# A change to a kernel

A Trainium2 kernel in raw Bass. Each change is traced through the code before it is run; then its result is given, and at the end why.

## The inputs

From the reference program:

~~~python
D_MODEL = 1024
BATCH = 1
SEQ = 512
DEPTH = 2
CTX_LEN = 256
GRID_W = 64
HEAD_DIM = 64
ROPE_BASE = 10000.0
EPS = 1e-6
NEG_INF = -1e30
GDN_HEADS = D_MODEL // 128
GDN_DIM = 64
GDN_CHUNK = 64
SHORT_CONV = 3
DIFF_HEADS = D_MODEL // 256
DIFF_DIM = 64
DIFF_VDIM = 2 * DIFF_DIM
Q_BLOCK = 128
SWA_HEADS = D_MODEL // 128
SWA_KV_HEADS = 2
SWA_GROUP = SWA_HEADS // SWA_KV_HEADS
SWA_WINDOW = 128
SWA_BLOCK = 128
HY_CH = D_MODEL // 2
HY_ORDER = 2
HY_BANDS = 16
HY_EMB = 1 + 2 * HY_BANDS
HY_HID = 64
HY_MIN_DECAY = math.log(1e-2) / 1.5
HY_MAX_DECAY = math.log(1e-2) / 0.3
D_FF = ((8 * D_MODEL // 3 + 127) // 128) * 128
FFN_CONV = 3
N_MOD = 6
AB_SPLITS = (3 * GDN_HEADS * GDN_DIM, GDN_HEADS * GDN_DIM, 2 * GDN_HEADS, 2 * GDN_HEADS,
             DIFF_HEADS * 2 * DIFF_DIM, DIFF_HEADS * 2 * DIFF_DIM, DIFF_HEADS * DIFF_VDIM)
AB_OUT = GDN_HEADS * GDN_DIM + DIFF_HEADS * DIFF_VDIM
CD_OUT = SWA_HEADS * HEAD_DIM + HY_CH
~~~

The reference program's inputs, by name, type and shape:

~~~text
x: float32 [1, 512, 1024]
c: float32 [1, 1024]
ctx: float32 [1, 256, 1024]
c_ctx: float32 [1024]
w_mod: float32 [2, 1024, 6144]
b_mod: float32 [2, 6144]
norm_g: float32 [2, 4, 1024]
ffn_w_up: float32 [2, 1024, 5632]
ffn_conv: float32 [2, 3, 5632]
ffn_w_down: float32 [2, 2816, 1024]
ab_w_in: float32 [1, 1024, 3616]
ab_w_out: float32 [1, 1024, 1024]
gdn_conv: float32 [1, 3, 1536]
gdn_a_log: float32 [1, 2, 8]
gdn_dt_bias: float32 [1, 2, 8]
gdn_norm_g: float32 [1, 64]
diff_lambda: float32 [1, 4, 64]
diff_norm_g: float32 [1, 128]
cd_w_in: float32 [1, 1024, 2304]
cd_w_out: float32 [1, 1024, 1024]
swa_sink: float32 [1, 8]
hy_conv: float32 [1, 3, 1536]
hy_w1: float32 [1, 33, 64]
hy_b1: float32 [1, 64]
hy_w2: float32 [1, 64, 64]
hy_b2: float32 [1, 64]
hy_w3: float32 [1, 64, 2048]
hy_freq: float32 [1, 2, 64]
hy_bias: float32 [1, 2, 512]
~~~

## The kernel

This version passes the check below. Parts that the changes do not touch are left out, as marked.

~~~python
import math
from contextlib import ExitStack
import numpy as np
import concourse.bass as bass
from concourse import mybir
F32 = mybir.dt.float32
ALU = mybir.AluOpType
ACT = mybir.ActivationFunctionType
AX = mybir.AxisListType
D = 1024
KT = D // 128
N_X, N_Z = 512, 256
N_ALL = N_X + N_Z
TX, TZ = N_X // 128, N_Z // 128
TT = TX + TZ
D_FF = 2816
FT = D_FF // 128
EPS = 1e-6
HEAD = 64
# ... lines 20 to 23 left out
CX, CZ = N_X // CHUNK, N_Z // CHUNK
# ... lines 25 to 64 left out
    both = lambda a: np.tile(a, (2, 1))
    two = lambda fwd, bwd: both(np.concatenate([fwd, bwd], axis=1))
# ... lines 67 to 105 left out
        self.at = 0
        self.mem = ctx.enter_context(nc.sbuf_tensor("mem", [128, 53200], F32))
        self.ps = ctx.enter_context(nc.psum_tensor("banks", [128, 8, 512], F32))
# ... lines 109 to 117 left out
        self.stat = self.room(256)
# ... lines 119 to 121 left out
        self.small = self.room(12 * 96 + 16)
# ... lines 123 to 166 left out
    def link(ins):
        count[0] += 1
        ins.then_inc(sem, 1)
        eng.wait_ge(sem, count[0])
# ... lines 171 to 179 left out
    def sem(name):
        c.spent.append(c.nc.alloc_semaphore(f"{name}_{n}"))
        return c.spent[-1]
# ... lines 183 to 185 left out
def load_inputs(c):
    nc, a = c.nc, c.a
    st, sem = stage(c)
# ... lines 189 to 198 left out
    with st, nc.Block() as block:
        table_in, rows_in, x_in, z_in = sem("table_in"), sem("rows_in"), sem("x_in"), sem("z_in")
        turned, columns = sem("turned"), sem("columns")
# ... lines 202 to 221 left out
        def _(pe):
            pe.wait_ge(table_in, 16)
            pe.wait_ge(rows_in, 16 * n_rows)
            for j, n in enumerate(sizes):
                last = nc.tensor.transpose(c.ps[:, j, 0:n], rows[0:n, j, :], c.tab["ident"][0:n, 0:n])
                last.then_inc(turned, 1)
        @block.vector
        def _(dve):
            for j, n in enumerate(sizes):
                dve.wait_ge(turned, j + 1)
# ... lines 232 to 249 left out
        self.mod, self.bias = c.arena[:, o:o + 1536], c.arena[:, o + 1536:o + 3072]
# ... lines 251 to 280 left out
    st, sem = stage(c)
# ... lines 282 to 305 left out
def spread_modulation(c, l):
    nc = c.nc
    st, sem = stage(c)
# ... lines 309 to 311 left out
    with st, nc.Block() as block:
        gate_rows, turned, columns = sem("gate_rows"), sem("turned"), sem("columns")
        gate, spread_dve, spread_act, act_chain = sem("gate"), sem("spread_dve"), sem("spread_act"), sem("act_chain")
        @block.tensor
        def _(pe):
# ... lines 317 to 323 left out
            last.then_inc(turned, 1)
# ... lines 325 to 338 left out
        def _(dve):
# ... lines 340 to 344 left out
            dve.wait_ge(turned, 1)
# ... lines 346 to 361 left out
        def _(act):
            link = chain(act, act_chain)
            if l == 0:
                for t in range(TT):
                    link(nc.scalar.activation(c.arena[:, 0:D], token_tile(c, t), ACT.Square,
                                              accum_out=norm_squares(c)[:, t:t + 1]))
            for n in range(4):
                w, r = n // 2, n % 2
                act.wait_ge(gate, n + 1)
                for g in range(2, 4):
                    nc.scalar.activation(c.gates[:, w, r, 256 * g:256 * g + 256],
                                         c.ps[:, 4 * (n % 2) + g, 0:256], ACT.Copy).then_inc(spread_act, 1)
# ... lines 374 to 377 left out
def norm_to_features(c, m, tiles):
    nc = c.nc
    st, sem = stage(c)
    y = c.arena[:, D:3 * D].rearrange("p (b d) -> p b d", b=2)
    rstd = c.stat[:, 0:TT]
    ht = ht_view(c)
    with st, nc.Block() as block:
        act_chain, stats, scaled = sem("act_chain"), sem("stats"), sem("scaled")
        turned, act_out, dve_out = sem("turned"), sem("act_out"), sem("dve_out")
        @block.scalar
        def _(act):
# ... lines 389 to 391 left out
            nc.scalar.activation(rstd[:, 0:n], rstd[:, 0:n], ACT.Exp, scale=-0.5).then_inc(stats, 1)
            for t in tiles:
                act.wait_ge(turned, 2 * t + 1)
                r = int(t >= TX)
                for k in range(4):
                    nc.scalar.activation(ht[:, k, t * 128:(t + 1) * 128], c.ps[:, (t % 4) * 2, k * 128:(k + 1) * 128],
                                         ACT.Identity, scale=c.coef[:, m, 0, r, k:k + 1],
                                         bias=c.coef[:, m, 1, r, k:k + 1]).then_inc(act_out, 1)
        @block.vector
        def _(dve):
            dve.wait_ge(stats, 1)
            for i in range(len(tiles) + 1):
                if i < len(tiles):
                    if i >= 2:
                        dve.wait_ge(turned, 2 * (i - 1))
                    nc.vector.tensor_scalar(y[:, i % 2, :], token_tile(c, tiles[i]), rstd[:, i:i + 1], None,
                                            ALU.mult).then_inc(scaled, 1)
                if i:
                    t = tiles[i - 1]
                    r = int(t >= TX)
                    dve.wait_ge(turned, 2 * i)
# ... lines 413 to 418 left out
        def _(pe):
            for t in tiles:
# ... lines 421 to 424 left out
                for k in range(KT):
                    last = nc.tensor.transpose(c.ps[:, (t % 4) * 2 + k // 4, (k % 4) * 128:(k % 4 + 1) * 128],
                                               y[:, t % 2, k * 128:(k + 1) * 128], c.tab["ident"])
                    if k % 4 == 3:
                        last.then_inc(turned, 1)
# ... lines 430 to 435 left out
        both = chunks(w)
# ... lines 437 to 456 left out
def project_features(c, name, n_tiles, dst, kind, z=N_Z, taps=None, cols=256, ahead=RING):
    nc = c.nc
    st, sem = stage(c)
    lo, _ = c.range_of[name]
    ht = ht_view(c)
    per = cols // 128
# ... lines 463 to 467 left out
    with st, nc.Block() as block:
        product, drained, done, last_out = sem("product"), sem("drained"), sem("done"), sem("last_out")
        rotated, dve_chain = sem("rotated"), sem("dve_chain")
# ... lines 471 to 501 left out
        def _(act):
# ... lines 503 to 505 left out
            for n in range(n_tiles):
                act.wait_ge(product, n + 1)
                px, pz = c.ps[:, 2 * (n % slots), :], c.ps[:, 2 * (n % slots) + 1, 0:z]
                if kind == "rope":
                    if n >= 2:
                        act.wait_ge(done, n - 1)
                    nc.scalar.activation(raw[:, n % 2, :], px, ACT.Copy).then_inc(drained, 1)
                elif conv:
                    nc.scalar.activation(dst[:, n, 0:N_X], px, ACT.Identity, scale=taps(1, n)).then_inc(drained, 1)
                else:
                    nc.scalar.activation(dst[:, n, 0:N_X], px, ACT.Silu if kind == "silu" else ACT.Copy)\
                        .then_inc(drained, 1)
                if z:
                    if conv:
                        nc.scalar.activation(dst[:, n, N_X:N_X + z], pz, ACT.Identity,
                                             scale=taps(1, n)).then_inc(drained, 1)
                    else:
                        nc.scalar.activation(dst[:, n, N_X:N_X + z], pz, ACT.Silu if kind == "silu" else ACT.Copy)\
# ... lines 524 to 529 left out
        def _(dve):
            link = chain(dve, dve_chain)
            for n in range(n_tiles):
# ... lines 533 to 539 left out
                elif conv:
# ... lines 541 to 543 left out
def convolve(c, link, y, px, pz, z, tap):
    v = c.nc.vector
    parts = [(y[:, 0:N_X], px, N_X)] + ([(y[:, N_X:N_X + z], pz, z)] if z else [])
    for out, src, n in parts:
        step = v.scalar_tensor_tensor(out[:, 1:n], src[:, 0:n - 1], tap(0), out[:, 1:n], ALU.mult, ALU.add)
        if n == parts[-1][2]:
            link(step)
    for out, src, n in parts:
        step = v.scalar_tensor_tensor(out[:, 0:n - 1], src[:, 1:n], tap(2), out[:, 0:n - 1], ALU.mult, ALU.add)
    return step
def project_tokens(c, name, src, k_tiles, loads_per, cols, tiles, dst, mod_layer=None, squares=False):
    nc = c.nc
    st, sem = stage(c)
# ... lines 557 to 561 left out
    units = [(j, t) for j in range(n_chunks) for t in tiles]
    m = Modulation(c, mod_layer)
    assert not side or m.LOADS == len(units) // 2
    with st, nc.Block() as block:
        product, act_out, dve_out = sem("product"), sem("act_out"), sem("dve_out")
        mod_in, mod_used, mod_drained, rows_in = sem("mod_in"), sem("mod_used"), sem("mod_drained"), sem("rows_in")
        act_chain = sem("act_chain")
# ... lines 569 to 600 left out
        def _(act):
            link = chain(act, act_chain)
            junk = c.small[:, 512:512 + cols]
            if side:
                m.load_rows(act, rows_in)
            def square(n):
                j, t = units[n]
                act.wait_ge(dve_out if n % 2 else act_out, n // 2 + 1)
                link(nc.scalar.activation(junk, dst(t, j), ACT.Square,
                                          accum_out=branch_squares(c, n_chunks)[:, t, j:j + 1]))
            for n, (j, t) in enumerate(units):
                if n % 2 == 0:
                    act.wait_ge(product, n + 1)
                    nc.scalar.activation(dst(t, j), c.ps[:, n % n_banks, 0:cols], ACT.Copy).then_inc(act_out, 1)
# ... lines 615 to 628 left out
                    dve.wait_ge(mod_used, 4 * (part + 1))
                    m.drain(part, 6 + part % 2).then_inc(mod_drained, 1)
def outc(c):
    return c.arena[:, 0:KT * N_ALL].rearrange("p (k t) -> p k t", k=KT)
def diff_buffers(c):
    o = KT * N_ALL
    qk = c.arena[:, o:o + 8 * N_ALL].rearrange("p (k t) -> p k t", k=8)
    v = c.arena[:, o + 8 * N_ALL:o + 8 * N_ALL + TT * 512].rearrange("p (t e) -> p t e", t=TT)
    return qk, v, o + 8 * N_ALL + TT * 512
def lambda_value(c):
    nc, a = c.nc, c.a
    st, sem = stage(c)
    lam = c.small[:, 0:256].rearrange("p (u d) -> p u d", u=4)
    prod = c.small[:, 256:384].rearrange("p (u d) -> p u d", u=2)
    dots = c.stat[:, 200:202]
    with st, nc.Block() as block:
        rows_in, multiplied, summed, exps, link_sem = (sem(n) for n in ("rows_in", "multiplied", "summed", "exps", "link"))
        @block.sync
        def _(sp):
            sp.dma_start(lam, a["diff_lambda"][0].partition_broadcast(128)).then_inc(rows_in, 16)
            sp.dma_start(c.stat[:, 204:205], a["diff_norm_g"][0].unsqueeze(1)).then_inc(rows_in, 16)
        @block.vector
        def _(dve):
            link = chain(dve, link_sem)
            dve.wait_ge(rows_in, 32)
            link(nc.vector.tensor_tensor(prod, lam[:, 0:4:2, :], lam[:, 1:4:2, :], ALU.mult))
            nc.vector.tensor_reduce(dots, prod, AX.X, ALU.add).then_inc(summed, 1)
            dve.wait_ge(exps, 1)
            link(nc.vector.tensor_tensor(c.stat[:, 203:204], dots[:, 1:2], dots[:, 0:1], ALU.subtract))
            link(nc.vector.tensor_scalar(c.stat[:, 203:204], c.stat[:, 203:204], -LAM_INIT, None, ALU.add))
            link(nc.vector.tensor_scalar(c.stat[:, 204:205], c.stat[:, 204:205], 1.0 - LAM_INIT, None, ALU.mult))
        @block.scalar
        def _(act):
            act.wait_ge(summed, 1)
            nc.scalar.activation(dots, dots, ACT.Exp).then_inc(exps, 1)
def diff_attention(c):
    nc = c.nc
    st, sem = stage(c)
    qk, v, o = diff_buffers(c)
    out = outc(c)
    prob = c.arena[:, o:o + 6 * N_ALL].rearrange("p (b s m) -> p b s m", b=3, s=2)
    o += 6 * N_ALL
# ... lines 671 to 688 stand in the diff
        def keys(u):
# ... lines 690 to 705 stand in the diff
                    pe.wait_ge(turned_sb, u)
                for m in keys(u):
                    last = nc.tensor.transpose(turn[:, m * 128:(m + 1) * 128],
                                               prob[:, u % 3, 0, m * 128:(m + 1) * 128], c.tab["ident"])
                last.then_inc(turned_ps, 1)
            def values(u):
                pe.wait_ge(turned_sb, u + 1)
                if u >= 2:
# ... lines 714 to 729 stand in the diff
                pe.wait_ge(normed, h + 1)
                if h >= 2:
                    pe.wait_ge(written, h - 1)
                for t in range(TT):
                    last = nc.tensor.transpose(flat[:, (h % 2) * 1024 + t * 128:(h % 2) * 1024 + (t + 1) * 128],
                                               by_unit[:, h * TT + t, :], c.tab["ident"])
                last.then_inc(back, 1)
        @block.scalar
        def _(act):
            link = chain(act, act_chain)
            def exps(u, s):
                first = units[u][2]
# ... lines 742 to 753 stand in the diff
                    if u >= 2:
                        act.wait_ge(valued, u - 1)
# ... lines 756 to 772 stand in the diff
                                     scale=c.stat[:, 204:205]).then_inc(written, 1)
        @block.vector
        def _(dve):
# ... lines 776 to 805 stand in the diff
                                        .to_broadcast([128, TT, 128]), ALU.mult).then_inc(normed, 1)
def gdn_buffers(c):
    o = KT * N_ALL
    qkv = c.arena[:, o:o + 12 * N_ALL].rearrange("p (k t) -> p k t", k=12)
    gate = c.arena[:, o + 12 * N_ALL:o + 16 * N_ALL].rearrange("p (k t) -> p k t", k=4)
    return qkv, gate, o + 16 * N_ALL
SMALL = ("g", "beta", "gc", "exp_gc", "exp_tail", "exp_last", "beta_exp_gc", "work")
def small(c, name):
    i = SMALL.index(name)
    return c.small[:, 96 * i:96 * i + 96]
def chunk_of(step, direction):
    if step < CZ:
        return N_X + CHUNK * (step if direction == 0 else CZ - 1 - step)
    return CHUNK * (step - CZ if direction == 0 else CX - 1 - (step - CZ))
def gdn_gates(c):
    nc, a = c.nc, c.a
    st, sem = stage(c)
    lo, _ = c.range_of["gdn_gates"]
    ht = ht_view(c)
    ba = gdn_buffers(c)[1][0:32, 0, :]
    raw = c.arena[:, c.arena_size - 192:].rearrange("p (s v) -> p s v", v=8)
    va = c.arena[:, c.arena_size - 400:c.arena_size - 384]
    rates = va[:, 0:16].rearrange("p (v s) -> p v s", v=2)
    by_head = c.arena[:, c.arena_size - 384:c.arena_size - 352].rearrange("p (i s) -> p i s", i=2)
    s24 = lambda n: small(c, n).rearrange("p (s v) -> p s v", v=4)
    by_dir = lambda ap, d: ap.rearrange("p (s u v) -> p s u v", u=2, v=4)[:, :, d, :]
    with st, nc.Block() as block:
        consts_in, product, drained, picked, summed = (sem(n) for n in ("consts_in", "product", "drained", "picked", "summed"))
        act_step, dve_step, rates_in = sem("act_step"), sem("dve_step"), sem("rates_in")
        @block.sync
        def _(sp):
            for i, name in enumerate(("gdn_a_log", "gdn_dt_bias")):
                sp.dma_start(by_head[:, i, :], a[name][0].rearrange("u h -> (u h)").partition_broadcast(128))\
                    .then_inc(consts_in, 16)
            c.issue(sp, "gdn_gates", lambda j: (product, 1))
        @block.tensor
        def _(pe):
            c.arrived(pe, lo)
            w = c.slot(lo, KT, 32)
            for x, n, bank in ((0, N_X, 0), (N_X, N_Z, 1)):
                for k in range(KT):
# ... lines 847 to 859 left out
            for r in range(2):
                nc.tensor.matmul(c.ps[:, 3 + r, 0:48], c.tab["tri2"][:, r * 128:(r + 1) * 128], by_dir(small(c, "g"), r),
                                 start=True, stop=True)
            nc.tensor.matmul(c.ps[:, 5, 0:96], c.tab["heads"], small(c, "g"), start=True, stop=True).then_inc(summed, 1)
        @block.vector
        def _(dve):
# ... lines 866 to 873 left out
            for hh in range(2):
                half = slice(64 * hh, 64 * hh + 64)
# ... lines 876 to 886 left out
            link(v.reciprocal(s24("beta"), s24("beta")))
# ... lines 888 to 890 left out
            g4 = small(c, "g").rearrange("p (s u v) -> p s u v", u=2, v=4)
# ... lines 892 to 894 left out
            for r in range(2):
                link(v.tensor_copy(by_dir(small(c, "gc"), r), c.ps[:, 3 + r, 0:48].rearrange("p (s v) -> p s v", v=4)))
            link(v.tensor_copy(small(c, "exp_last"), c.ps[:, 5, 0:96]))
            link(v.tensor_tensor(small(c, "exp_tail"), small(c, "exp_last"), small(c, "gc"), ALU.subtract))
            dve.wait_ge(act_step, 7)
            link(v.tensor_tensor(small(c, "beta_exp_gc"), small(c, "beta"), small(c, "exp_gc"), ALU.mult))
        @block.scalar
        def _(act):
            link = chain(act, act_step)
            act.wait_ge(dve_step, 1)
            link(nc.scalar.activation(s24("beta"), raw[:, :, 0:4], ACT.Exp, scale=-1.0))
            act.wait_ge(dve_step, 4)
            link(nc.scalar.activation(s24("work"), s24("work"), ACT.Exp))
            link(nc.scalar.activation(rates[:, 0, :], rates[:, 0, :], ACT.Exp))
            link(nc.scalar.activation(s24("work"), s24("work"), ACT.Ln, bias=1.0))
            act.wait_ge(dve_step, 14)
            nc.scalar.activation(small(c, "exp_gc"), small(c, "gc"), ACT.Exp).then_inc(act_step, 1)
            nc.scalar.activation(small(c, "exp_last"), small(c, "exp_last"), ACT.Exp).then_inc(act_step, 1)
            nc.scalar.activation(small(c, "exp_tail"), small(c, "exp_tail"), ACT.Exp).then_inc(act_step, 1)
def head_norm(c, buf, tiles, n_sum, extra, finish, sq, root):
    nc = c.nc
    st, sem = stage(c)
    sq, root = (ap.rearrange("p (b t) -> p b t", t=N_ALL) for ap in (sq, root))
    flat = c.ps.rearrange("p b n -> p (b n)")
    with st, nc.Block() as block:
        squared, summed, logged, rooted, dve_chain = \
            (sem(n) for n in ("squared", "summed", "logged", "rooted", "dve_chain"))
# ... lines 922 to 932 left out
        def _(act):
            def square(n):
                if n < len(tiles):
                    if n >= 2:
                        act.wait_ge(summed, n - 1)
                    nc.scalar.activation(sq[:, n % 2, :], buf[:, tiles[n], :], ACT.Square).then_inc(squared, 1)
            square(0)
            for n in range(len(tiles)):
                square(n + 1)
                act.wait_ge(summed, n + 1)
                nc.scalar.activation(root[:, n, :], flat[:, (n % 4) * 1024:(n % 4) * 1024 + N_ALL],
                                     ACT.Ln, bias=EPS, scale=1.0 / n_sum).then_inc(logged, 1)
            for n in range(len(tiles)):
                act.wait_ge(logged, n + 1)
                nc.scalar.activation(root[:, n, :], root[:, n, :], ACT.Exp, bias=extra(n),
                                     scale=-0.5).then_inc(rooted, 1)
        @block.vector
        def _(dve):
            link = chain(dve, dve_chain)
            for n in range(len(tiles)):
                dve.wait_ge(rooted, n + 1)
# ... lines 954 to 965 left out
def chunk_products(c):
    nc = c.nc
    st, sem = stage(c)
# ... lines 969 to 971 left out
    bank = lambda g, what: c.ps[:, 4 * (g % 2) + what, :]
    groups = N_ALL // 128
    q_and_k = qkv.rearrange("p (u k) t -> p k u t", u=3)[:, :, 0:2]
    def place(copy, g, what, cross):
        for chunk in range(2):
            hh = 1 - chunk if cross else chunk
            t = slice(128 * g + 64 * chunk, 128 * g + 64 * chunk + 64)
            src = bank(g, what)[64 * chunk:64 * chunk + 64, :].rearrange("p (v h e) -> p v h e", v=4, h=2)[:, :, hh]
            last = copy((k_rows, v)[what][64 * hh:64 * hh + 64, :, t], src)
        return last
    with st, nc.Block() as block:
        turned, multiplied, dve_drained, act_drained = (sem(n) for n in ("turned", "multiplied", "dve_drained", "act_drained"))
        @block.tensor
        def _(pe):
            for g in range(groups):
# ... lines 987 to 992 left out
                last.then_inc(turned, 1)
                for half in range(2):
                    t = slice(128 * g + 64 * half, 128 * g + 64 * half + 64)
                    for p in range(4):
                        for hh in range(2):
                            pa = slice(64 * hh, 64 * hh + 64)
# ... lines 999 to 1003 left out
        def _(act):
            for g in range(groups):
                act.wait_ge(turned, g + 1)
                copy = lambda dst, src: nc.scalar.activation(dst, src, ACT.Copy)
                place(copy, g, 0, False)
                place(copy, g, 1, False).then_inc(act_drained, 1)
        @block.vector
        def _(dve):
            for g in range(groups):
                dve.wait_ge(act_drained, g + 1)
                place(nc.vector.tensor_copy, g, 0, True)
                place(nc.vector.tensor_copy, g, 1, True)
                dve.wait_ge(multiplied, g + 1)
                for half in range(2):
                    t = slice(128 * g + 64 * half, 128 * g + 64 * half + 64)
# ... lines 1019 to 1024 left out
class DeltaBuffers:
    def __init__(self, c):
        qkv, _, o = gdn_buffers(c)
        x, z = (ap.rearrange("p t d -> p (t d)") for ap in (c.x, c.z))
        cut = lambda ap, at: [ap[:, i:i + 512] for i in range(at, ap.shape[1] - 511, 512)]
        pool = cut(c.arena, o + 4 * N_ALL) + cut(c.ring, 4 * N_ALL) + [c.tab["cos"], c.tab["sin"]] + idle_tables(c)
        pool += cut(x, 0) + cut(z, 0)
        take = lambda n: [pool.pop() for _ in range(n)]
        self.q, self.k, self.v = (qkv[:, 4 * i:4 * i + 4, :] for i in range(3))
        self.kd, self.Y, self.S, self.T, self.X, self.D = (take(2) for _ in range(6))
        self.A, self.E, self.qd = (take(4) for _ in range(3))
        self.g_tri, self.kept, self.r, self.k_tail = take(4)
        self.v_new = self.r
def delta_rule(c):
    nc = c.nc
    st, sem = stage(c)
# ... lines 1041 to 1047 left out
    rows = lambda name, s: small(c, name)[:, 8 * s:8 * s + 8].unsqueeze(2).to_broadcast([128, 8, 64])
    rows_r = lambda name, s, r: small(c, name)[:, 8 * s + 4 * r:8 * s + 4 * r + 4].unsqueeze(2).to_broadcast([128, 4, 64])
# ... lines 1050 to 1054 left out
    halves = (slice(0, 64), slice(64, 128))
    NL = len(LEVELS)
    PE_STEPS, DVE_STEPS = 2 + 2 * NL, 2 + 3 * NL
    first = lambda s: s < CZ // 2 or CZ <= s < CZ + CX // 2
    GR, LEVEL, REC, OUT = 0, (1, 2), (3, 4), 5
    blocks = [(p, pa, slice(64 * p, 64 * p + 64)) for p in range(4) for pa in halves]
    both = [(pa, slice(64 * n, 64 * n + 64)) for n in range(8) for pa in halves]
    pair = lambda b: (2 * b, 2 * b + 1) if 0 <= b < STEPS // 2 else None
    with st, nc.Block() as block:
# ... lines 1064 to 1067 left out
        qk_ready, inverse, out_ps, out_added = (sem(n) for n in ("qk_ready", "inverse", "out_ps", "out_added"))
        level_ps, level_sb, less_eye, of_four = ([sem(f"{n}{i}") for i in range(2)]
                                                 for n in ("level_ps", "level_sb", "less_eye", "of_four"))
        state, v_ready, kept = (sem(n) for n in ("state", "v_ready", "kept"))
# ... lines 1072 to 1074 left out
        def _(pe):
# ... lines 1076 to 1107 left out
            def new_values(s):
                pe.wait_ge(inverse, s + 1)
# ... lines 1110 to 1187 left out
        def _(act):
            f = nc.scalar.activation
            def row_decay(s):
# ... lines 1191 to 1193 left out
                f(m.qd[s % 4], c.ps[:, GR, :], ACT.Exp).then_inc(decays_q, 1)
            def decay(s):
                f(m.E[s % 4], m.E[s % 4], ACT.Abs).then_inc(abs_done, 1)
                act.wait_ge(abs_done, s + 1)
                f(m.E[s % 4], m.E[s % 4], ACT.Exp, scale=-1.0).then_inc(decays, 1)
            def inverse_of_four(s):
                act.wait_ge(level_ps[s % 2], PE_STEPS * (s // 2) + 2)
                f(m.D[s % 2], c.ps[:, LEVEL[s % 2], :], ACT.Copy).then_inc(of_four[s % 2], 1)
            def values(s):
                for r in range(2):
                    act.wait_ge(v_ps[r], s + 1)
                f(m.v_new.rearrange("p (u n) -> p u n", u=2), c.ps[:, REC[0]:REC[1] + 1, 0:256], ACT.Copy).then_inc(v_ready, 1)
# ... lines 1206 to 1230 left out
        def _(pool):
# ... lines 1232 to 1242 left out
            def below_four(s):
# ... lines 1244 to 1246 left out
                tt(four(m.X[s % 2]), four(m.A[s % 4]), mask(0), ALU.mult).then_inc(n_ready, 1)
            def from_eye(s):
                pool.wait_ge(n_ready, s + 1)
                if s >= 2:
                    pool.wait_ge(inverse, s - 1)
                tt(eight(m.D[s % 2]), eye, eight(m.X[s % 2]), ALU.subtract).then_inc(less_eye[s % 2], 1)
# ... lines 1253 to 1269 left out
            def scale_inverse(s):
# ... lines 1271 to 1274 left out
                tt(eight(m.Y[s % 2]), eight(m.D[s % 2]), rows("beta", s), ALU.mult).then_inc(inverse, 1)
# ... lines 1276 to 1280 left out
            def keep_state(s):
                pool.wait_ge(state, s + 1)
                tt(eight(m.kept), eight(m.S[s % 2]), rows("exp_last", s), ALU.mult).then_inc(kept, 1)
# ... lines 1284 to 1316 left out
        def _(dve):
# ... lines 1318 to 1327 left out
            def turn_four(s):
                dve.wait_ge(n_ready, s + 1)
                v.transpose(m.T[s % 2], m.X[s % 2]).then_inc(level_sb[s % 2], 1)
# ... lines 1331 to 1333 left out
            def turn_inverse_of_four(s):
                dve.wait_ge(of_four[s % 2], s // 2 + 1)
                v.transpose(m.X[s % 2], m.D[s % 2]).then_inc(level_sb[s % 2], 1)
# ... lines 1337 to 1343 left out
            def turn(s, n):
                dve.wait_ge(level_sb[s % 2], DVE_STEPS * (s // 2) + 5 + 3 * n)
                v.transpose(m.X[s % 2], m.D[s % 2]).then_inc(level_sb[s % 2], 1)
# ... lines 1347 to 1351 left out
            def states(s):
                for r in range(2):
                    dve.wait_ge(state_ps[r], s + 1)
                dve.wait_ge(kept, s + 1)
# ... lines 1356 to 1431 left out
    st, sem = stage(c)
# ... lines 1433 to 1454 left out
def mix_and_up(c, l, z, name, src):
    nc, a = c.nc, c.a
    st, sem = stage(c)
    tiles = list(range(TT if z else TX))
    last_pair = len(tiles) - 2
    units = [(j, t) for p in tiles[::2] for j in range(4) for t in (p, p + 1)]
# ... lines 1461 to 1469 left out
    junk, wide_junk = c.arena[:, o + 4 * D:o + 4 * D + 256], c.small[:, 0:D]
    rstd, norm_rstd = c.stat[:, 0:TT], c.stat[:, 16:16 + TT]
    squares = branch_squares(c, 4)
    early, late = ((0, N_X), (N_X, N_ALL)) if z else ((0, 256), (256, N_X))
    with st, nc.Block() as block:
        product, act_out, dve_out, squared = (sem(n) for n in ("product", "act_out", "dve_out", "squared"))
        summed, rooted, scaled_branch, added = (sem(n) for n in ("summed", "rooted", "scaled_branch", "added"))
        norm_rooted, scaled, turned, act_norm, dve_norm = (sem(n) for n in ("norm_rooted", "scaled", "turned",
                                                                          "act_norm", "dve_norm"))
        act_chain, up_product, drained, convolved, gated, done, dve_chain = \
            (sem(n) for n in ("act_chain", "up_product", "drained", "convolved", "gated", "done", "dve_chain"))
# ... lines 1481 to 1485 left out
        def _(pe):
# ... lines 1487 to 1496 left out
            def turn(i):
# ... lines 1498 to 1504 left out
                last.then_inc(turned, 1)
# ... lines 1506 to 1553 left out
        def _(act):
            f = nc.scalar.activation
            square_link, link = chain(act, squared), chain(act, act_chain)
            def keep(n):
                j, t = units[n]
                act.wait_ge(product, n + 1)
                if t >= 4:
                    act.wait_ge(turned, t - 3)
                f(y[:, t % 4, 256 * j:256 * j + 256], c.ps[:, unit_banks[n % 4], 0:256], ACT.Copy).then_inc(act_out, 1)
# ... lines 1563 to 1566 left out
            def branch_root(i):
                act.wait_ge(summed, i + 1)
                f(rstd[:, i:i + 1], rstd[:, i:i + 1], ACT.Sqrt, bias=EPS, scale=1.0 / D).then_inc(rooted, 1)
            def norm_root(i):
                act.wait_ge(added, i + 1)
                link(f(wide_junk, token_tile(c, i), ACT.Square, accum_out=norm_squares(c)[:, i:i + 1]))
                f(norm_rstd[:, i:i + 1], norm_squares(c)[:, i:i + 1], ACT.Sqrt, bias=EPS, scale=1.0 / D).then_inc(norm_rooted, 1)
            def modulate(i):
                act.wait_ge(turned, i + 1)
# ... lines 1576 to 1596 left out
            for n in range(FT):
                for half in range(2):
# ... lines 1599 to 1603 left out
                    f(dst[:, 0:N_X], c.ps[:, bank, :], ACT.Identity, scale=middle_tap(n, half)).then_inc(drained, 1)
                    if z:
                        f(dst[:, N_X:n_all], c.ps[:, bank + 1, 0:z], ACT.Identity,
                          scale=middle_tap(n, half)).then_inc(drained, 1)
# ... lines 1608 to 1611 left out
        def _(dve):
# ... lines 1613 to 1615 left out
            def keep(n):
                j, t = units[n]
                dve.wait_ge(product, n + 1)
                if t >= 4:
                    dve.wait_ge(turned, t - 3)
                v.tensor_copy(y[:, t % 4, 256 * j:256 * j + 256], c.ps[:, unit_banks[n % 4], 0:256]).then_inc(dve_out, 1)
            def sum_squares(i):
                dve.wait_ge(squared, per_pair * (i // 2) + 7 + i % 2)
                v.reduce_sum(rstd[:, i:i + 1], squares[:, i, :], AX.X).then_inc(summed, 1)
            def add(i):
                dve.wait_ge(rooted, i + 1)
# ... lines 1627 to 1631 left out
            def scale(i):
# ... lines 1633 to 1635 left out
            def modulate(i):
                dve.wait_ge(turned, i + 1)
# ... lines 1638 to 1674 left out
class Spread:
    def __init__(self, c, l, sem):
        self.c, self.l, self.m = c, l, Modulation(c, l)
        self.turned, self.columns, self.gate_rows, self.gate, self.gates_dve, self.gates_act = (
            sem(n) for n in ("columns_turned", "columns", "gate_rows", "gate", "gates_dve", "gates_act"))
    def turn_columns(self, half, banks):
# ... lines 1681 to 1688 left out
        last.then_inc(self.turned, 1)
    def keep_columns(self, dve, half, banks):
        c = self.c
        v = c.nc.vector
        dve.wait_ge(self.turned, half + 1)
# ... lines 1694 to 1734 left out
class RowChain:
    def __init__(self, c, sem, n_chunks, ht=None):
# ... lines 1737 to 1739 left out
        self.rstd, self.norm_rstd = c.stat[:, 0:TT], c.stat[:, 16:16 + TT]
        self.junk = c.small[:, 512:512 + 128]
        names = ("squared", "summed", "rooted", "inverted", "gated", "added", "norm_squared", "norm_rooted", "norm_inverted",
                 "scaled", "turned", "act_norm", "dve_norm")
        (self.squared, self.summed, self.rooted, self.inverted, self.gated, self.added, self.norm_squared, self.norm_rooted,
         self.norm_inverted, self.scaled, self.turned, self.act_norm, self.dve_norm) = (sem(n) for n in names)
    def sum_squares(self, dve, i, squared):
        dve.wait_ge(self.squared, squared)
        self.c.nc.vector.reduce_sum(self.rstd[:, i:i + 1], self.squares[:, i, :], AX.X).then_inc(self.summed, 1)
    def branch_root(self, act, i):
        act.wait_ge(self.summed, i + 1)
        self.c.nc.scalar.activation(self.rstd[:, i:i + 1], self.rstd[:, i:i + 1], ACT.Sqrt, bias=EPS,
                                    scale=1.0 / D).then_inc(self.rooted, 1)
    def add(self, dve, i):
        c, y = self.c, self.y
        v = c.nc.vector
        dve.wait_ge(self.rooted, i + 1)
        v.reciprocal(self.rstd[:, i:i + 1], self.rstd[:, i:i + 1]).then_inc(self.inverted, 1)
# ... lines 1758 to 1762 left out
    def norm_root(self, act, i):
        c = self.c
        act.wait_ge(self.added, i + 1)
        c.nc.scalar.activation(self.y[:, i, :], token_tile(c, i), ACT.Square,
                               accum_out=norm_squares(c)[:, i:i + 1]).then_inc(self.norm_squared, 1)
        act.wait_ge(self.norm_squared, i + 1)
        c.nc.scalar.activation(self.norm_rstd[:, i:i + 1], norm_squares(c)[:, i:i + 1], ACT.Sqrt, bias=EPS,
                               scale=1.0 / D).then_inc(self.norm_rooted, 1)
    def scale(self, dve, i):
        v = self.c.nc.vector
        dve.wait_ge(self.norm_rooted, i + 1)
        v.reciprocal(self.norm_rstd[:, i:i + 1], self.norm_rstd[:, i:i + 1]).then_inc(self.norm_inverted, 1)
# ... lines 1775 to 1777 left out
    def turn(self, pe, i, banks):
# ... lines 1779 to 1786 left out
        last.then_inc(self.turned, 1)
    def modulate_act(self, act, i, banks):
        c = self.c
        act.wait_ge(self.turned, i + 1)
# ... lines 1791 to 1795 left out
    def modulate_dve(self, dve, i, banks):
        c = self.c
        dve.wait_ge(self.turned, i + 1)
# ... lines 1799 to 1804 left out
class Down:
    CHUNKS, BANKS = 8, 4
    def __init__(self, c, l, groups, sem, rows, side=None):
        self.c, self.rows, self.side = c, rows, side
        self.lo = c.range_of[f"down{l}"][0]
        self.units = [(u, j, t) for u, group in enumerate(groups) for j in range(self.CHUNKS) for t in group]
# ... lines 1811 to 1844 left out
    def keep_act(self, act, n):
        _, j, t = self.units[n]
        act.wait_ge(self.product, n + 1)
        self.c.nc.scalar.activation(self.rows.y[:, t, 128 * j:128 * j + 128], self.c.ps[:, n % self.n_banks, 0:128],
                                    ACT.Copy).then_inc(self.act_out, 1)
# ... lines 1850 to 1860 left out
    def square(self, act, n):
# ... lines 1862 to 1865 left out
        self.c.nc.scalar.activation(self.rows.junk, self.rows.y[:, t, 128 * j:128 * j + 128], ACT.Square,
                                    accum_out=self.rows.squares[:, t, j:j + 1]).then_inc(self.rows.squared, 1)
class Features:
    def __init__(self, c, name, n_tiles, dst, kind, sem, banks, z=0, taps=None, cols=256, work=None):
        self.c, self.name, self.n_tiles, self.dst, self.kind, self.z, self.taps = c, name, n_tiles, dst, kind, z, taps
        self.lo, self.per, self.banks, self.cols = c.range_of[name][0], cols // 128, banks, cols
        self.per_tile = 2 if z else 1
        names = ("product", "drained", "done", "rotated", "chain")
        self.product, self.drained, self.done, self.rotated, self.dve_chain = (sem(f"{name}_{n}") for n in names)
# ... lines 1875 to 1930 left out
        link = chain(dve, self.dve_chain)
# ... lines 1932 to 1946 left out
    st, sem = stage(c)
# ... lines 1948 to 2104 left out
def down_and_store(c):
    nc = c.nc
    st, sem = stage(c)
    rows = RowChain(c, sem, Down.CHUNKS)
    down = Down(c, 1, [(0, 1), (2, 3)], sem, rows)
    n_units, half = len(down.units), len(down.units) // 2
# ... lines 2111 to 2168 left out
def cd_buffers(c):
    at = [KT * N_ALL]
# ... lines 2171 to 2180 left out
    prob = take(3 * 640).rearrange("p (b m) -> p b m", b=3)
    turned = take(2 * 640).rearrange("p (b m) -> p b m", b=2)
    return out, q, k, k2, v, prob, turned, u, work
def window_attention(c):
    nc, a = c.nc, c.a
    st, sem = stage(c)
    out, q_, k_, k2, v_, prob, turned, _, _ = cd_buffers(c)
    top, neg, total, sink_exp = (c.stat[:, 2 * i:2 * i + 2] for i in range(4))
    sink, neg_sink = c.stat[:, 16:24], c.stat[:, 24:32]
    units = [(q, h) for q in range(TX) for h in range(8)]
    n_units = len(units)
    scale = HEAD ** -0.5
    flat = c.ps.rearrange("p b n -> p (b n)")
    score = lambda u: flat[:, (u % 2) * 1024:(u % 2) * 1024 + 640]
    turn = flat[:, 2048:2048 + 640]
    window = lambda q: range(max(0, q - 1), min(TX, q + 2))
    tiles = lambda q: [TX, TX + 1] + list(window(q))
    with st, nc.Block() as block:
        names = ("sink_in", "ready", "scored", "maxed", "exped", "sink_exped", "weighed", "turned_ps", "turned_sb",
                 "valued", "written", "dve_chain")
        sink_in, ready, scored, maxed, exped, sink_exped, weighed, turned_ps, turned_sb, valued, written, dve_chain = \
# ... lines 2202 to 2206 left out
        def _(pe):
            pe.wait_ge(ready, 1)
            for i in range(n_units + 3):
                if i < n_units:
# ... lines 2211 to 2214 left out
                    lhs, keys, s = q_[pa, h // 2, q * 128:(q + 1) * 128], k2[pa, h // 4, :], score(i)
                    w = window(q)
                    first = w[0] * 128
# ... lines 2218 to 2246 left out
        def _(act):
            for i in range(n_units + 2):
# ... lines 2249 to 2255 left out
                if i < n_units:
# ... lines 2257 to 2261 left out
                    nc.scalar.activation(prob[:, i % 3, 0:n], score(i)[:, 0:n], ACT.Exp, bias=neg[:, i % 2:i % 2 + 1],
                                         scale=scale, accum_out=total[:, i % 2:i % 2 + 1]).then_inc(exped, 1)
                    nc.scalar.activation(sink_exp[:, i % 2:i % 2 + 1], sink[:, h:h + 1], ACT.Exp,
                                         bias=neg[:, i % 2:i % 2 + 1]).then_inc(sink_exped, 1)
# ... lines 2266 to 2308 left out
        at = [KT * N_X]
# ... lines 2310 to 2326 left out
        self.small = c.small[:, 0:256]
def turn_tiles(c, jobs, copies=()):
    nc = c.nc
    st, sem = stage(c)
    with st, nc.Block() as block:
        turned, act_out, dve_out, copied = sem("turned"), sem("act_out"), sem("dve_out"), sem("copied")
# ... lines 2333 to 2358 left out
    st, sem = stage(c)
# ... lines 2360 to 2403 left out
def filter_lags(c, hy, order):
    nc = c.nc
    st, sem = stage(c)
    sq = hy.tmp
    with st, nc.Block() as block:
        product, decayed, squared, used, summed, act_chain, combined = \
# ... lines 2410 to 2459 left out
def transform(c, src, hy, values, finish, finish_pool=None, join=None):
    nc = c.nc
    st, sem = stage(c)
    with st, nc.Block() as block:
# ... lines 2464 to 2476 left out
        def _(dve):
            link = chain(dve, chained)
            for f in range(2):
                for s in range(2):
                    dve.wait_ge(product, 2 * f + s + 1)
                    dve.wait_ge(even_out, 2 * f + s + 1)
                    total, mirrored, odd = values(s, 0, f), values(s, 1, f), c.ps[:, 4 * f + 2 * s + 1, :]
# ... lines 2484 to 2510 left out
    st, sem = stage(c)
# ... lines 2512 to 2541 left out
        first = 256 * (t % 2) + t // 2
# ... lines 2543 to 2556 left out
        one, part, other = (hy.tmp[:, i, :] for i in (4, 5, 6))
        for mirror, total in enumerate((one, other)):
# ... lines 2559 to 2624 left out
~~~

## The check

Each version is built for the chip and then run in the instruction-level simulator with its race detector on. The run must end, and the outputs must be finite and agree with the reference within bounds. A version can fail by a data race, a semaphore race, a deadlock, NaN or inf, wrong values, a read of memory that it has not written, or a refusal by the build. The simulator fills memory that was never written with NaN and refuses most reads of bytes that still belong to an earlier tile.

## Change 1, to the kernel above

~~~diff
--- before.py
+++ after.py
@@ -671,18 +671,24 @@
     turned = c.arena[:, o:o + 2 * N_ALL].rearrange("p (b m) -> p b m", b=2)
     raw = out[:, 0:4, :]
     by_unit = raw.rearrange("p k t -> p (k t)").rearrange("p (n e) -> p n e", e=128)
-    top, neg, total, lam = (c.stat[:, i * 4:i * 4 + 4].rearrange("p (b s) -> p b s", b=2) for i in range(4))
+    top, neg = (c.stat[:, i * 4:i * 4 + 4].rearrange("p (b s) -> p b s", b=2) for i in range(2))
+    total = c.stat[:, 64:72].rearrange("p (b s) -> p b s", s=2)
+    inverse = c.stat[:, 72:80].rearrange("p (b s) -> p b s", s=2)
+    ratio = c.stat[:, 80:84]
     rstd = c.stat[:, 16:16 + 4 * TT]
-    junk = c.small[:, 0:128]
+    junk = c.small[:, 768:896]
     units = [(q, h, 0) for h in range(4) for q in range(TX)] + [(q, h, N_X) for h in range(4) for q in (TX, TX + 1)]
     n_units = len(units)
     place = lambda u: units[u][1] * TT + units[u][0]
     scale = HEAD ** -0.5
     flat = c.ps.rearrange("p b n -> p (b n)")
-    score = lambda s: flat[:, s * 1024:s * 1024 + N_ALL]
-    turn = flat[:, 2048:2048 + N_ALL]
+    def score(u, s):
+        o = 1536 * (u % 2) + N_ALL * s
+        return flat[:, o:o + N_ALL]
+    turn = flat[:, 3072:3072 + N_ALL]
+    valued_at = lambda u: flat[:, 3840 + 128 * (u % 2):3968 + 128 * (u % 2)]
     with st, nc.Block() as block:
-        scored, maxed, exped, weighed = sem("scored"), sem("maxed"), sem("exped"), sem("weighed")
+        scored, maxed, exped, weighed = [sem("scored_0"), sem("scored_1")], sem("maxed"), sem("exped"), sem("weighed")
         turned_ps, turned_sb, valued, kept = sem("turned_ps"), sem("turned_sb"), sem("valued"), sem("kept")
         rooted, normed, back, written = sem("rooted"), sem("normed"), sem("back"), sem("written")
         dve_chain, act_chain = sem("dve_chain"), sem("act_chain")
@@ -690,16 +696,19 @@
             return range(units[u][2] // 128, TT)
         @block.tensor
         def _(pe):
-            def scores(u, s):
+            def scores(u):
                 q, h, first = units[u]
-                if u:
-                    pe.wait_ge(exped, 2 * (u - 1) + s + 1)
-                r = slice(64 * s, 64 * s + 64)
-                lhs = qk[r, h, q * 128:(q + 1) * 128]
-                if not first:
-                    nc.tensor.matmul(score(s)[:, 0:N_X], lhs, qk[r, 4 + h, 0:N_X], start=True, stop=True)
-                nc.tensor.matmul(score(s)[:, N_X:N_ALL], lhs, qk[r, 4 + h, N_X:N_ALL],
-                                 start=True, stop=True).then_inc(scored, 1)
+                if u >= 2:
+                    pe.wait_ge(exped, 2 * (u - 2) + 2)
+                cut = 1024 - N_ALL
+                parts = [(1, N_X, N_ALL), (0, N_X, N_ALL)] if first else \
+                    [(0, 0, N_X), (1, 0, cut), (1, cut, N_ALL), (0, N_X, N_ALL)]
+                for s, a, b in parts:
+                    r = slice(64 * s, 64 * s + 64)
+                    last = nc.tensor.matmul(score(u, s)[:, a:b], qk[r, h, q * 128:(q + 1) * 128], qk[r, 4 + h, a:b],
+                                            start=True, stop=True)
+                    if b == N_ALL:
+                        last.then_inc(scored[s], 1)
             def turn_unit(u):
                 pe.wait_ge(weighed, u + 1)
                 if u:
@@ -714,16 +723,14 @@
                     pe.wait_ge(kept, u - 1)
                 h = units[u][1]
                 for m in keys(u):
-                    last = nc.tensor.matmul(c.ps[:, 6 + u % 2, 0:128], turned[:, u % 2, m * 128:(m + 1) * 128],
+                    last = nc.tensor.matmul(valued_at(u), turned[:, u % 2, m * 128:(m + 1) * 128],
                                             v[:, m, h * 128:(h + 1) * 128], start=m == keys(u)[0], stop=m == TT - 1)
                 last.then_inc(valued, 1)
             for i in range(n_units + 3):
                 if i < n_units:
-                    scores(i, 0)
+                    scores(i)
                 if 0 <= i - 2 < n_units:
                     turn_unit(i - 2)
-                if i < n_units:
-                    scores(i, 1)
                 if 0 <= i - 3 < n_units:
                     values(i - 3)
             for h in range(4):
@@ -742,12 +749,13 @@
                 act.wait_ge(maxed, 2 * u + s + 1)
                 if u >= 3:
                     act.wait_ge(turned_ps, u - 2)
-                nc.scalar.activation(prob[:, u % 3, s, first:N_ALL], score(s)[:, first:N_ALL], ACT.Exp,
+                nc.scalar.activation(prob[:, u % 3, s, first:N_ALL], score(u, s)[:, first:N_ALL], ACT.Exp,
                                      bias=neg[:, u % 2, s:s + 1], scale=scale,
-                                     accum_out=total[:, u % 2, s:s + 1]).then_inc(exped, 1)
+                                     accum_out=total[:, u % 4, s:s + 1]).then_inc(exped, 1)
             for i in range(n_units + 4):
                 if i < n_units:
                     exps(i, 0)
+                    exps(i, 1)
                 if 0 <= i - 2 < n_units:
                     u = i - 2
                     act.wait_ge(turned_ps, u + 1)
@@ -756,17 +764,15 @@
                     first = units[u][2]
                     nc.scalar.activation(turned[:, u % 2, first:N_ALL], turn[:, first:N_ALL],
                                          ACT.Copy).then_inc(turned_sb, 1)
-                if i < n_units:
-                    exps(i, 1)
                 if 0 <= i - 4 < n_units:
                     u = i - 4
                     act.wait_ge(valued, u + 1)
-                    nc.scalar.activation(by_unit[:, place(u), :], c.ps[:, 6 + u % 2, 0:128], ACT.Copy).then_inc(kept, 1)
+                    nc.scalar.activation(by_unit[:, place(u), :], valued_at(u), ACT.Copy,
+                                         scale=inverse[:, u % 4, 0:1]).then_inc(kept, 1)
                     act.wait_ge(kept, u + 1)
                     link(nc.scalar.activation(junk, by_unit[:, place(u), :], ACT.Square,
                                               accum_out=rstd[:, place(u):place(u) + 1]))
-            link(nc.scalar.activation(rstd, rstd, ACT.Ln, bias=EPS, scale=1.0 / 128))
-            nc.scalar.activation(rstd, rstd, ACT.Exp, scale=-0.5).then_inc(rooted, 1)
+            nc.scalar.activation(rstd, rstd, ACT.Sqrt, bias=EPS, scale=1.0 / 128).then_inc(rooted, 1)
             for h in range(4):
                 act.wait_ge(back, h + 1)
                 nc.scalar.activation(out[:, 4 + h, :], flat[:, (h % 2) * 1024:(h % 2) * 1024 + N_ALL], ACT.Copy,
@@ -776,30 +782,31 @@
             link = chain(dve, dve_chain)
             def maxima(u, s):
                 first = units[u][2]
-                dve.wait_ge(scored, 2 * u + s + 1)
-                link(nc.vector.reduce_max(top[:, u % 2, s:s + 1], score(s)[:, first:N_ALL], AX.X))
+                dve.wait_ge(scored[s], u + 1)
+                link(nc.vector.reduce_max(top[:, u % 2, s:s + 1], score(u, s)[:, first:N_ALL], AX.X))
                 if u >= 2:
                     dve.wait_ge(exped, 2 * u - 2)
                 nc.vector.tensor_scalar(neg[:, u % 2, s:s + 1], top[:, u % 2, s:s + 1], -scale, None,
                                         ALU.mult).then_inc(maxed, 1)
             for i in range(n_units + 1):
                 if i < n_units:
-                    maxima(i, 0)
+                    for s in range(2):
+                        maxima(i, s)
                 if i:
                     u = i - 1
                     first = units[u][2]
-                    b = u % 2
+                    b = u % 4
                     dve.wait_ge(exped, 2 * u + 2)
-                    link(nc.vector.reciprocal(total[:, b, :], total[:, b, :]))
-                    link(nc.vector.tensor_tensor(lam[:, b, 1:2], total[:, b, 1:2], c.stat[:, 203:204], ALU.mult))
-                    link(nc.vector.tensor_scalar(prob[:, u % 3, 1, first:N_ALL], prob[:, u % 3, 1, first:N_ALL],
-                                                 lam[:, b, 1:2], None, ALU.mult))
-                    nc.vector.scalar_tensor_tensor(prob[:, u % 3, 0, first:N_ALL], prob[:, u % 3, 0, first:N_ALL],
-                                                   total[:, b, 0:1], prob[:, u % 3, 1, first:N_ALL],
+                    if u >= 4:
+                        dve.wait_ge(kept, u - 3)
+                    link(nc.vector.reciprocal(inverse[:, b, :], total[:, b, :]))
+                    link(nc.vector.scalar_tensor_tensor(ratio[:, b:b + 1], inverse[:, b, 1:2], c.stat[:, 203:204],
+                                                        total[:, b, 0:1], ALU.mult, ALU.mult))
+                    nc.vector.scalar_tensor_tensor(prob[:, u % 3, 0, first:N_ALL], prob[:, u % 3, 1, first:N_ALL],
+                                                   ratio[:, b:b + 1], prob[:, u % 3, 0, first:N_ALL],
                                                    ALU.mult, ALU.add).then_inc(weighed, 1)
-                if i < n_units:
-                    maxima(i, 1)
             dve.wait_ge(rooted, 1)
+            link(nc.vector.reciprocal(rstd, rstd))
             for h in range(4):
                 units_of = by_unit[:, h * TT:(h + 1) * TT, :]
                 nc.vector.tensor_tensor(units_of, units_of, rstd[:, h * TT:(h + 1) * TT].unsqueeze(2)
~~~

### Trace

1. Hunks in diff order.
- Stat layout: `total` moves to stat 64:72 and gains 4 slots, `inverse` is stat 72:80, `ratio` is stat 80:84, `lam` goes, and `junk` moves to small 768:896.
- PSUM layout: `score(u, s)` is double-buffered at 1536*(u%2)+768*s, `turn` is 3072:3840, and `valued_at` is 3840:3968 or 3968:4096.
- `scored` becomes two semaphores.
- PE: `scores(u)` issues both values of `s` in a `parts` order, and `values` writes `valued_at(u)`.
- ACT: both `exps` run first, the value copy takes `scale=inverse`, and `Sqrt` replaces Ln and Exp.
- DVE: both maxima run first, normalisation is deferred through `ratio`, and a reciprocal of `rstd` is added.

2. Space and bank arithmetic. A bank holds 512 fp32.
- Even u: s=0 covers 0:768 (bank 0 and the first half of bank 1), and s=1 covers 768:1536 (the second half of bank 1, and bank 2).
- Odd u: bank 3, bank 4 split in the same way, and bank 5.
- `turn` covers bank 6 and bank 7 columns 0:256. Both `valued_at` slots are in bank 7, columns 256:384 and 384:512.
- Does a matmul cross a bank? With cut = 256, even u writes 0:512, 768:1024, 1024:1536 and 512:768. Odd u writes 1536:2048, 2304:2560, 2560:3072 and 2048:2304. None crosses.
- For `first` = 512, the writes are 1280:1536 and 512:768, and exactly the slice `[first:N_ALL]` is read later. No unwritten bytes are read.

3. Written bits. In bank 1 the last part uses `start=True` and clears the bits of s=1's columns. The Trainium skill's PSUM page says that only bits are cleared, not data, and nothing accumulates there afterwards. In bank 7 the accumulation of `values(u)` runs over `keys(u)` with no transpose between, so no open group loses its bits. Sums stay right.

4. PE against DVE on the shared bank 1. For a full unit the parts end with `(0, N_X, N_ALL)`, so `scored[0]` rises last. DVE runs `maxima(u, 0)` first with `dve.wait_ge(scored[s], u + 1)`, hence after every score write of u. The next PE scores, u+1, use banks 3 to 5. `scores(u+2)` waits for `exped` 2u+2, after both reads of u. Closed for PE against both readers in the score banks.

5. Row tiles on PE. The order of banks is 0, 1, 2, 1 with rows 0, 64, 64, 0. The two bank 1 writers come from different row tiles and are separated by the 512-column write of bank 2, which is on the same row tile as the first of them. MATMULs complete in program order, and the last part can overlap the bank 2 one. No adjacent pair shares a bank, so this is not counted as a fault.

6. ACT against DVE in the score banks. `maxima(u, 0)` ends with `.then_inc(maxed, 1)`, giving 2u+1. `exps(u, 0)` waits for `maxed` 2u+0+1 and then reads banks 0 and 1 (for u=0, columns 0:768). Meanwhile DVE goes straight to `maxima(u, 1)`, waits only for `scored[1]`, which is already met, and reads 768:1536, banks 1 and 2. Does anything order the two reads of bank 1? For u=0 no wait on `exped` is taken. For u=2 the wait `exped` 2 concerns unit 0 only and is no help. Both engines therefore have bank 1 reads outstanding together, across all 128 partitions. The Trainium skill's PSUM page counts ScalarE reads against VectorE reads of one bank and quadrant as a collision even at disjoint columns. A byte-level race detector would not object to two reads, so the stronger case needs a write.

7. Bank 7, PE write against ACT read. Middle trip i=6: PE issues `scores(6)`, `turn_unit(4)`, `values(3)`. `turn_unit(4)` ends with `turned_ps` 5. `values(3)` waits for `turned_sb` 4, the copy of unit 3, and for `kept` 2. The wait of `turn_unit(4)` was already `turned_sb` 4, so that condition holds before `values(3)` is reached.
ACT at i=6 waits for `turned_ps` 5 and `valued` 3 and copies `turn[:, 0:768]`, including bank 7 columns 0:256. PE at that moment may write `values(3)` at 3968:4096, bank 7 as well. Neither waits for the other: `turned_sb` 5 is asked for only by `values(4)`, and ACT asks for `valued` 4 only for its later copy of unit 3.

8. Is there another pair in bank 7? At ACT i=6 the value copy reads `valued_at(2)` after `valued` 3. PE's `values(3)` asks only for `kept` 2, units 0 and 1. So the write of slot 1 can coincide with the read of slot 0, in the same bank. Similarly `turn_unit(5)` waits for `weighed` 6 and `turned_sb` 5, neither of which covers ACT's read of `valued_at(2)`. The removed addresses `c.ps[:, 6 + u % 2, 0:128]` gave each slot its own bank and left `turn` in banks 4 and 5. The bytes remain disjoint; the bank does not.

9. Semaphores and slots. `total[u%4]` is rewritten by `exps(u)` after `maxed` of u, which DVE issues after the linked reads of unit u-4. `inverse[b]` waits for `kept` u-3, unit u-4. For u=4 that is `kept` 1, produced at ACT trip 4, which needs `maxed` of 4 (DVE trip 4), while the waiter is DVE trip 5. No cycle. ACT's read of `inverse` comes after `valued`, which follows `turned_sb`, `turned_ps` and `weighed`, and DVE's `link` waited for the reciprocal before that. Each `scored[s]` is raised by PE alone. The last trips, i=24 to 27, only drain.

10. Arithmetic. The sum is p0 + (inv1·λ·total0)·p1, scaled by inv0 on the copy: inv0·p0 + λ·inv1·p1, as before. `stat[:, 203:204]` is still written by `lambda_value`. `Sqrt` followed by `link(nc.vector.reciprocal(rstd, rstd))` equals the old exponent of -0.5, and `normed` waits for the link. The operands are legal for their engines. `rstd` is 16:40, clear of 64:84. Other users of those stat columns are in omitted lines.

11. Weighing. Values, counts and slots hold. The new layout packs unordered engines into one bank: bank 7 (PE write against ACT read) from the first steady trips, and banks 1 and 4 (ACT and DVE reads). The first overlap by time is the bank 1 read pair, and the write pair of steps 7 and 8 is the firmest. What remains uncertain is whether the detector judges PSUM by bank or by bytes; by bytes, nothing found would stop the run. The forecast is a bank conflict, with a substantial share left for a pass.

Verdict before the run: it fails with a data race (chance of passing: 45 in 100).

### Result

The version failed with a data race.

~~~text
PsumBankConflict: PSUM bank conflict (core 0): PE WRITE(banks) and the earlier PE WRITE(banks) both use PSUM bank 1, partitions 0-31, and nothing orders them: the earlier instruction is PE instruction #526 and engine PE is only synchronized with PE instructions through #524. PSUM collision: two Tensor Engine matmuls from different row tiles (stationary operands at SBUF partitions 64 and 0, tiling mode 64x128) write the same PSUM bank quadrant (partitions 0-127 and 0-127) without ordering. The PE array runs different row tiles of one tiling mode concurrently; on trn2 this is NRT error 1004 (PSUM_COLLISION) at 4 or more fp32 columns per matmul and silently wrong sums at 1-2 columns.
Prior Instruction I-1206 :  PE Matmult out=[dt.float32@banks_set+768:[[4096, 128], [1, 256]]] in=[dt.float32@mem_set+3444353:[[53200, 64], [1, 256]], dt.float32@mem_set+3441281:[[53200, 64], [1, 128]]] start_tensor_calc=True stop_tensor_calc=True tile_size=(64, 128) tile_position=(64, 0) 
Current Instruction I-1208 :  PE Matmult out=[dt.float32@banks_set+512:[[4096, 128], [1, 256]]] in=[dt.float32@mem_set+40065:[[53200, 64], [1, 256]], dt.float32@mem_set+36481:[[53200, 64], [1, 128]]] start_tensor_calc=True stop_tensor_calc=True tile_size=(64, 128) tile_position=(0, 0)  update:S[scored_0_8]++1
~~~

## Trying a fix

Step 5 saw this pair but wrongly cleared it. The earlier instruction, #526 (I-1206), writes columns 768 to 1023 at tile position (64, 0); the current one, I-1208, writes 512 to 767 at (0, 0). They are parts `(1, 0, cut)` and `(0, N_X, N_ALL)` of unit 0, both in bank 1. Queue order does not separate row tiles, and the bank 2 matmul between them is no wait. The new `score(u, s)` packing set this off. Before the last part PE needs a completion: `scored[1]`, raised by the third part, supplies it without a new semaphore. The same sharing by bank needs mending between the two readers of bank 1 (step 6), and between PE and ACT in bank 7 (steps 7 and 8).

~~~diff
--- before.py
+++ after.py
@@ -705,4 +705,6 @@
                     [(0, 0, N_X), (1, 0, cut), (1, cut, N_ALL), (0, N_X, N_ALL)]
                 for s, a, b in parts:
+                    if s == 0 and a:
+                        pe.wait_ge(scored[1], u + 1)
                     r = slice(64 * s, 64 * s + 64)
                     last = nc.tensor.matmul(score(u, s)[:, a:b], qk[r, h, q * 128:(q + 1) * 128], qk[r, 4 + h, a:b],
@@ -720,6 +722,6 @@
             def values(u):
                 pe.wait_ge(turned_sb, u + 1)
-                if u >= 2:
-                    pe.wait_ge(kept, u - 1)
+                if u:
+                    pe.wait_ge(kept, u)
                 h = units[u][1]
                 for m in keys(u):
@@ -730,8 +732,8 @@
                 if i < n_units:
                     scores(i)
+                if 0 <= i - 3 < n_units:
+                    values(i - 3)
                 if 0 <= i - 2 < n_units:
                     turn_unit(i - 2)
-                if 0 <= i - 3 < n_units:
-                    values(i - 3)
             for h in range(4):
                 pe.wait_ge(normed, h + 1)
@@ -747,5 +749,5 @@
             def exps(u, s):
                 first = units[u][2]
-                act.wait_ge(maxed, 2 * u + s + 1)
+                act.wait_ge(maxed, 2 * u + 2)
                 if u >= 3:
                     act.wait_ge(turned_ps, u - 2)
@@ -765,6 +767,6 @@
                     nc.scalar.activation(turned[:, u % 2, first:N_ALL], turn[:, first:N_ALL],
                                          ACT.Copy).then_inc(turned_sb, 1)
-                if 0 <= i - 4 < n_units:
-                    u = i - 4
+                if 0 <= i - 3 < n_units:
+                    u = i - 3
                     act.wait_ge(valued, u + 1)
                     nc.scalar.activation(by_unit[:, place(u), :], valued_at(u), ACT.Copy,
~~~

`scored[1]` now separates the row tiles, and `maxed` 2u+2 puts both maxima before either exponential. In bank 7, `values(u)` follows the copy of turn u and `kept` u; ACT reads unit u's values after turn u+1 has been written, and turn u+2 follows that read. The new risk is a cycle: in trip i, `values(i - 3)` needs only ACT's trip i-1, so none appears. Stat and small columns used in left-out lines remain uncertain. Chance of passing: 84 in 100.

The patched version passed the check.

The run confirms the forecast for the simulator; the patched version was not run on a chip. The patch cures the row-tile fault. The `maxed`, `kept` and trip-order edits were not tested alone, so "needs mending" is argued, not shown. Given up, among others, are `exps(u, 0)` beside `maxima(u, 1)`, and a write to one `valued_at` slot during a read of the other. With `first` = 512 the two values of `s` share no bank, so there the `scored[1]` wait and the raised `maxed` count exceed the need.

## Why change 1 failed

The rule is in the message and on the Trainium skill's PSUM page: different row tiles may not access one bank at the same time, and software must order them. The kernel's `s * 1024` gave each `s` its own two banks.

A chip may be exposed too: that page measured a collision error for such writes. Whether the 512-column matmul keeps this pair apart is not run.

The trace in hindsight. The verdict reached the outcome by a wrong cause: step 5 had the real pair and dropped it, "so this is not counted as a fault".

Step 7, "asked for only by `values(4)`": `turn_unit(5)` asks for `turned_sb` 5 too. "ACT asks for `valued` 4 only for its later copy of unit 3": the turn copy of unit 5 asks too.

Step 8, "asks only for `kept` 2": also `turned_sb` 4.

Step 1, "gains 4 slots": two become four.

Step 2, "the writes are 1280:1536 and 512:768": that holds for even u; odd u writes 2816:3072 and 2048:2304.

Step 11, "The first overlap by time is the bank 1 read pair": the PE pair comes earlier. Its by-bytes doubt is settled for two PE writes from different row tiles: the bank counts, though the bytes are disjoint. The run stopped there, so it does not judge the pairs of steps 6 to 8; the patched version orders them.

To carry over. When two matmuls of one tiling mode from different row tiles (here operands starting at partitions 0 and 64) write the same PSUM bank and quadrant, look for a wait, direct or through another engine, or an explicit drain, that puts the first write's completion before the second; a matmul to another bank in between did not satisfy the check.
